# A change to a kernel

A Trainium2 kernel in Tile. Each change is traced through the code before it is run; then its result is given, and at the end why.

## The inputs

From the reference program:

~~~python
D_MODEL = 1024
BATCH = 1
SEQ = 256
DEPTH = 2
N_MIXERS = 2
N_RET_LAYERS = (DEPTH + 1) // 2
N_MLA_LAYERS = DEPTH // 2
MIX_WIDTH = D_MODEL
MEM_LEN = 256
MEM_HEADS = 4
MEM_HEAD_DIM = 64
MEM_WIDTH = MEM_HEADS * MEM_HEAD_DIM
TOK_WIDTH = MIX_WIDTH - MEM_WIDTH
RET_HEADS = 6
RET_DK = 128
RET_DV = TOK_WIDTH // RET_HEADS
RET_CHUNK = 128
RET_IN = 4 * TOK_WIDTH + MEM_WIDTH
MLA_HEADS = 6
MLA_NOPE = 64
MLA_ROPE = 32
MLA_DV = TOK_WIDTH // MLA_HEADS
MLA_Q_RANK = 256
MLA_KV_RANK = 128
MLA_IN = MLA_Q_RANK + MLA_KV_RANK + MLA_ROPE + MEM_WIDTH
MLA_SCALE = (MLA_NOPE + MLA_ROPE) ** -0.5
Q_BLOCK = 128
D_FF = 2816
FFN_RES_WEIGHT = 0.5
ROPE_THETA = 10000.0
NORM_EPS = 1e-6
MIX_WIDTH_2 = D_MODEL
ATTN_HEADS = 8
ATTN_HEAD_DIM = 64
ATTN_DIM = ATTN_HEADS * ATTN_HEAD_DIM
CONV_DIM = D_MODEL // 4
CONV_WIDTH = 3
POOL_WINDOWS = (2, 4, 8, 16)
N_POOL_GROUPS = len(POOL_WINDOWS)
POOL_DIM = D_MODEL // 4
POOL_GD = POOL_DIM // N_POOL_GROUPS
RMS_EPS = 1e-6
def setup_inputs(seed=0):
    out = dict(first_inputs(seed))
    for name, value in second_inputs(seed + 1).items():
        if name != "x":
            out[name + "_2"] = value
    return out
def setup_inputs(seed=0):
    import zlib
    import numpy as np
    out = dict(_drawn_inputs(seed))
    spreads = {}
    factors = {'mem_norm': 6.028,
     'ret_head_norm': 7.554,
     'mla_q_norm': 4.536,
     'mla_kv_norm': 3.075,
     'pool_scale_2': 3.431}
    for name, (base, spread) in spreads.items():
        noise = np.random.default_rng([zlib.crc32(name.encode()), seed]).standard_normal(out[name].shape)
        drawn = base * np.exp(spread * noise) if base else spread * noise
        out[name] = __import__('jax').numpy.asarray(drawn.astype(out[name].dtype))
    for name, factor in factors.items():
        out[name] = (out[name] * factor).astype(out[name].dtype)
    return out
~~~

## The kernel

This version passes the check below. Parts that the changes do not touch are left out, as marked.

~~~python
import math
from contextlib import ExitStack
import concourse.bass as bass
import concourse.tile as tile
from concourse import mybir
from concourse.masks import make_identity
from concourse._compat import with_exitstack
F32 = mybir.dt.float32
F32R = mybir.dt.float32r
BF16 = mybir.dt.bfloat16
I32 = mybir.dt.int32
AF = mybir.ActivationFunctionType
ALU = mybir.AluOpType
AX = mybir.AxisListType
PSUM = bass.MemoryType.PSUM
P = 128
D = 1024
KD = 8
S = 256
FF = 2816
NJ = FF // 256
EPS = 1e-6
NEG = -1.0e30
CH = 2048
# ... lines 25 to 31 stand in the diff
M2_ORDER = (3, 2, 0, 1)
@with_exitstack
def tile_kernel(ctx: ExitStack, tc: tile.TileContext, a: dict, out: bass.AP):
    nc = tc.nc
    V, A, G, TE = nc.vector, nc.scalar, nc.gpsimd, nc.tensor
    const = ctx.enter_context(tc.tile_pool(name="const", bufs=1))
    wraw = ctx.enter_context(tc.tile_pool(name="wraw", bufs=RAW))
    wsp = ctx.enter_context(tc.tile_pool(name="wsp", bufs=RING))
    st = ctx.enter_context(tc.tile_pool(name="st", bufs=6))
# ... lines 41 to 44 left out
    def f32(ap):
        return ap.bitcast(F32)
# ... lines 47 to 49 left out
    def add(key, parts, held=False):
        plan.append((key, parts, held))
    def plan_rows(key, w, lo, n, k0, nk, held=False):
        add(key, [((nk, n), 0, kpn(w)[:, k0:k0 + nk, lo:lo + n])], held)
# ... lines 54 to 56 left out
    def plan_gu(b, l, f, j):
        for hf in range(2):
            ks = slice(4 * hf, 4 * hf + 4)
            cs = slice(256 * j, 256 * j + 256)
# ... lines 61 to 87 left out
    def plan_ret():
        w = a["ret_w_in"][0]
        def blocks(name, lo):
            for hf in range(2):
                plan_rows(("ret", name, 0, hf), w, lo, 512, 4 * hf, 4)
            plan_rows(("ret", name, 1, 0), w, lo + 512, 256, 0, 8)
# ... lines 94 to 96 left out
        plan_rows(("ret", "qm"), w, 3072, 256, 0, 8)
        blocks("v", 1536)
        blocks("g", 2304)
        plan_out("ret_o", a["w_o"][0], RET_ORDER)
    def plan_mla():
        w = a["mla_w_in"][0]
# ... lines 103 to 112 stand in the diff
        for hf in range(2):
            plan_rows(("m2", "v", hf), w, 1024, 512, 4 * hf, 4)
        for name, lo in (("q0", 0), ("k0", 512), ("q1", 256), ("k1", 768),
                         ("p", 2304), ("c", 1792), ("h", 2048), ("b", 1536)):
            plan_rows(("m2", name), w, lo, 256, 0, 8)
# ... lines 118 to 146 left out
        for dims, pos, src in plan[i][1]:
# ... lines 148 to 156 left out
    def emit_unit():
# ... lines 158 to 166 left out
            split_t[i] = (where.tile([P, CH], F32R, tag="hi", name="hi", bufs=bufs),
                          where.tile([P, CH], F32R, tag="lo", name="lo", bufs=bufs))
        hi, lo = split_t[i]
# ... lines 170 to 172 left out
        cs = slice(c0, c1)
        A.copy(hi[:, cs], r[:, cs])
        V.tensor_tensor(out=lo[:, cs], in0=r[:, cs], in1=f32(hi[:, cs]), op=ALU.subtract)
# ... lines 176 to 184 left out
    def pump(units):
        cols = 1024 * units
        while cols > 0 and (cur["col"] or may_start()):
            emit_unit()
            cols -= cur["unit"]
    class Chunk:
        def __init__(self, key):
            i = cur["take"]
            assert plan[i][0] == key, (plan[i][0], key)
            cur["take"] += 1
            while cur["split"] <= i:
                assert cur["col"] or may_start(), key
                emit_unit()
            self.i, self.key = i, key
            self.hi, self.lo = split_t.pop(i)
            self.n = self.hi.shape[1]
        def free(self):
            released.add(self.i)
    def tform(po, xh, xl, k, t, ch, kk, cols, start, stop):
        ts = slice(P * t, P * t + P)
        if len(ch.hi.shape) == 4:
            wh = ch.hi[:, kk].rearrange("p s b -> p (s b)")
            wl = ch.lo[:, kk].rearrange("p s b -> p (s b)")
        else:
            wh, wl = ch.hi[:, kk, cols], ch.lo[:, kk, cols]
# ... lines 210 to 221 stand in the diff
        cs = slice(P * m, P * m + P)
        for k in range(KD):
            TE.matmul(po, lhsT=ch.hi[:, k, cs], rhs=xh[:, k, :], start=k == 0, stop=False)
            TE.matmul(po, lhsT=ch.hi[:, k, cs], rhs=xl[:, k, :], start=False, stop=False)
            TE.matmul(po, lhsT=ch.lo[:, k, cs], rhs=xh[:, k, :], start=False, stop=k == KD - 1)
    def out_part(acc, lh, ll, ch, k0, t, start, stop):
        ts = slice(P * t, P * t + P)
        cols = [slice(512 * n, 512 * n + 512) for n in range(2)]
        groups = [(n,) for n in range(2)] if stop else [(0, 1)]
        for ns in groups:
            for kk in range(ch.n):
# ... lines 233 to 237 left out
                for n in ns:
                    TE.matmul(acc[:, n, :], lhsT=lw, rhs=ch.hi[:, kk, cols[n]], start=False, stop=s1)
    def acc_tile(t):
        return psA.tile([P, 2, 512], F32, tag=f"acc{t}", name=f"acc{t}")
    def g_tile():
        return psG.tile([P, 512], F32, tag="g", name="g")
    def t_tile():
        return psT.tile([P, 512], F32, tag="tr", name="tr")
    def transpose(o, i):
        TE.transpose(o, i, ident[0:i.shape[0], 0:i.shape[0]])
    def split_to(hi, lo, src):
# ... lines 249 to 256 stand in the diff
    mhalf = const.tile([P, 8], F32, name="mhalf")
    gT = const.tile([P, KD, 25], F32, name="gT")
    sT = const.tile([P, 2, 16], F32, name="sT")
    cosr = const.tile([P, 2, 64], F32, name="cosr")
    sinr = const.tile([P, 2, 64], F32, name="sinr")
    cosm = const.tile([P, 2, 16], F32, name="cosm")
    sinm = const.tile([P, 2, 16], F32, name="sinm")
# ... lines 264 to 274 stand in the diff
        A.activation(junk, src, AF.Square, scale=1.0 / 32.0, accum_out=ms)
        return rsq(ms, name)
    def tx(t, src, gcol, xh, xl):
        ts = slice(P * t, P * t + P)
        for g in range(2):
            tr = t_tile()
            for i in range(4):
                k = 4 * g + i
                transpose(tr[:, P * i:P * i + P], src[:, P * k:P * k + P])
            tmp = txp.tile([P, 4, P], F32, tag="txtmp", name="txtmp", bufs=2)
            V.tensor_tensor(
                out=tmp, in0=tr.rearrange("p (k n) -> p k n", k=4),
                in1=gT[:, 4 * g:4 * g + 4, gcol:gcol + 1].to_broadcast([P, 4, P]), op=ALU.mult)
            split_to(xh[:, 4 * g:4 * g + 4, ts], xl[:, 4 * g:4 * g + 4, ts], tmp)
    def next_x(gcol):
        def fn(t):
# ... lines 291 to 296 stand in the diff
    def post(t, acc, weight, last=False):
        sc = math.sqrt(1.0 / (D * weight * weight))
        ms = st.tile([P, 2], F32, tag="ms2", name="ms2")
        m1 = st.tile([P, 1], F32, tag="m1", name="m1")
        r = st.tile([P, 1], F32, tag="rpost", name="rpost")
        fg = txp.tile([P, D], F32, tag="fg", name="fg", bufs=2)
        cols = [slice(512 * n, 512 * n + 512) for n in range(2)]
        for n in range(2):
            A.activation(junk[:, cols[n]], acc[:, n, :], AF.Square, scale=sc, accum_out=ms[:, n:n + 1])
            if n == 1:
                V.scalar_tensor_tensor(out=m1, in0=ms[:, 0:1], scalar=EPS / (weight * weight), in1=ms[:, 1:2],
# ... lines 308 to 317 left out
    def turn(src, nk, *dsts):
        n = src.shape[0]
        tr = t_tile()
        for k in range(nk):
            transpose(tr[:, n * k:n * k + n], src[:, P * k:P * k + P])
        tr = tr[:, 0:n * nk].rearrange("p (k r) -> p k r", k=nk)
        for dst, ks, rs in dsts:
# ... lines 325 to 328 left out
        A.dma_start(out=rows[0][0:12, :], in_=a["norm_g_2"].rearrange("l r d -> (l r) d"))
        for r0, n, src in ((CONV, 256, a["conv_w_2"].rearrange("l w c -> (l w) c")), (PSC, 256, a["pool_scale_2"]),
                           (QN, 256, a["mla_q_norm"]), (KVN, 128, a["mla_kv_norm"]),
                           (HN, 128, a["ret_head_norm"].rearrange("o h d -> (o h) d")),
                           (NS, D, a["mem_norm"].rearrange("(o d) -> o d", o=1))):
            A.dma_start(out=rows[1][r0:r0 + src.shape[0], 0:n], in_=src)
    def rest_of_rows():
        turn(rows[0][0:12, :], KD, (gT[:, :, 12:24], slice(0, KD), slice(0, 12)))
        turn(rows[1][0:NS + 1, :], KD, (sT, slice(0, 2), slice(0, NS)), (gT[:, :, 24:25], slice(0, KD), slice(NS, NS + 1)))
    with tc.tile_pool(name="pool0", bufs=1) as pool0:
# ... lines 339 to 341 left out
        A.dma_start(out=row, in_=a["norm_gains"].rearrange("l r d -> (l r) d"))
        emit_dma()
        nc.sync.dma_start(out=xs[1], in_=a["x"][0, P:S, :])
        emit_dma()
        V.memset(warm, 0.0)
# ... lines 347 to 352 stand in the diff
    def rope_tables(pool):
        A.dma_start(out=lgd, in_=a["ret_log_decay"].rearrange("o w h -> (o w h)").partition_broadcast(P))
        posi = pool.tile([P, 2], I32, name="posi", bufs=1)
        for t in range(2):
            A.dma_start(out=posi[:, t:t + 1], in_=a["positions"][0:1, P * t:P * t + P].rearrange("o p -> p o"))
        posf = pool.tile([P, 2], F32, name="posf", bufs=1)
        invf = pool.tile([P, 80], F32, name="invf", bufs=1)
        for i in range(64):
            G.memset(invf[:, i:i + 1], 1.0 / (10000.0 ** (2 * i / 128)))
# ... lines 362 to 369 stand in the diff
            magic = 12582912.0
            V.tensor_scalar(kk_, ang, 1.0 / TWO_PI, None, op0=ALU.mult)
            V.tensor_scalar(kk_, kk_, magic, None, op0=ALU.add)
            V.tensor_scalar(kk_, kk_, magic, None, op0=ALU.subtract)
            rem, parts = TWO_PI, []
            for _ in range(3):
                e = math.floor(math.log2(rem))
                c = math.floor(rem / 2.0 ** (e - 7)) * 2.0 ** (e - 7)
                parts.append(c)
                rem -= c
            parts.append(rem)
# ... lines 381 to 388 left out
            A.activation(sinm, ang[:, :, 64:80], AF.Sin)
            A.activation(cosr, kk_[:, :, 0:64], AF.Sin)
            A.activation(cosm, kk_[:, :, 64:80], AF.Sin)
        return rest
    def ffn(b, l, f, tx1, nxt, last=False, extra=None):
        row = 6 * l + (1 if f == 0 else 5)
        key = (b, l, f)
        with tc.tile_pool(name="ffn", bufs=2) as pool:
            cur["held"] = pool
            held.clear()
            load_pgain(row, b)
# ... lines 400 to 435 stand in the diff
                if j not in dc:
                    dc[j] = Chunk(("dn",) + key + (j,))
                if acc[t] is None:
                    acc[t] = acc_tile(t)
                out_part(acc[t], ah[j], al[j], dc[j], 0, t, j == 0, j == NJ - 1)
                if t == 1:
# ... lines 442 to 465 stand in the diff
                    load_rows()
# ... lines 467 to 481 stand in the diff
            dn(NJ - 3, 1, 0)
            dn(NJ - 2, 1, 0)
            if not last:
                nxt(0)
            dn(NJ - 1, 1, 0)
            post(1, acc[1], 0.5, last)
            cur["held"] = None
    def out_proj(key, mixh, mixl, order, nxt, before=None, fill=None):
        acc = [acc_tile(t) for t in range(2)]
        ch = [Chunk((key, order[0]))]
# ... lines 492 to 502 left out
        for i in range(1, 4):
            if i == 3:
                nxt(0)
                pump(4)
            out_part(acc[1], mixh, mixl, ch[i], 2 * order[i], 1, False, i == 3)
            ch[i].free()
        post(1, acc[1], 1.0)
        pump(4)
    class Memory:
        def __init__(self, l, pool, ep):
# ... lines 513 to 534 stand in the diff
        def kblk(self, m):
            if m == 0:
                self.c = Chunk(("mem", self.l, "k"))
                self.po = g_tile()
            block_s(self.po[:, S * m:S * m + S], self.c, m, self.h, self.lo)
            if m == 1:
                self.c.free()
                A.copy(self.kT, self.po.rearrange("p (m s) -> p m s", m=2))
    class MemAttn:
        def __init__(self, mem, qmT, scale, pool, tag, bufs, mixh, mixl):
            self.mem, self.qmT, self.scale, self.pool, self.tag, self.bufs = mem, qmT, scale, pool, tag, bufs
            self.mix = (mixh, mixl)
            self.p, self.pT = {}, {}
        def s(self, t):
            po = acc_tile(t)
            for pr in range(2):
                for e in range(2):
                    rs = slice(64 * e, 64 * e + 64)
                    TE.matmul(po[:, e, S * pr:S * pr + S], lhsT=self.qmT[rs, pr, P * t:P * t + P],
                              rhs=self.mem.kT[rs, pr, :], start=True, stop=True)
            nm = st.tile([P, 4], F32, tag="nm", name="nm")
            V.tensor_reduce(out=nm, in_=po.rearrange("p e (r s) -> p (e r) s", r=2), axis=AX.X, op=ALU.max)
            sc = self.scale[t]
            sm = st.tile([P, 4], F32, tag="sm", name="sm")
            if sc is None:
                V.tensor_scalar(nm, nm, -0.125, None, op0=ALU.mult)
                sc = 0.125
            else:
                V.tensor_scalar(nm, nm, sc, -1.0, op0=ALU.mult, op1=ALU.mult)
            p = self.pool.tile([P, 4, S], F32, tag=self.tag, name="mp", bufs=self.bufs)
            for h in range(4):
                A.activation(p[:, h, :], po[:, h // 2, S * (h % 2):S * (h % 2) + S], AF.Exp,
                             bias=nm[:, h:h + 1], scale=sc, accum_out=sm[:, h:h + 1])
            V.reciprocal(sm, sm)
            for h in range(4):
                V.tensor_scalar(p[:, h, :], p[:, h, :], sm[:, h:h + 1], None, op0=ALU.mult)
            self.p[t] = p
        def tr(self, t):
            p = self.p.pop(t)
            pT = self.pool.tile([P, 2, 4, P], F32, tag=self.tag, name="mpT", bufs=self.bufs)
            for m in range(2):
                q = t_tile()
                for h in range(4):
                    transpose(q[:, P * h:P * h + P], p[:, h, P * m:P * m + P])
                A.copy(pT[:, m], q.rearrange("p (h n) -> p h n", h=4))
            self.pT[t] = pT
        def o(self, t):
            pT = self.pT.pop(t)
            po = t_tile()
            for h in range(4):
                e, pr = h // 2, h % 2
                for m in range(2):
                    TE.matmul(po[64 * e:64 * e + 64, P * pr:P * pr + P],
                              lhsT=self.mem.v[:, m, P * pr + 64 * e:P * pr + 64 * e + 64],
                              rhs=pT[:, m, h, :], start=m == 0, stop=m == 1)
            ts = slice(P * t, P * t + P)
            split_to(self.mix[0][:, 6:8, ts], self.mix[1][:, 6:8, ts],
                     po[:, 0:2 * P].rearrange("p (k n) -> p k n", k=2))
    def retention(tx1, nxt):
        with tc.tile_pool(name="ret", bufs=1) as pool, ExitStack() as late:
# ... lines 595 to 601 left out
            qmT = pool.tile([P, 2, S], F32, name="qmT")
# ... lines 603 to 605 left out
            ep = early.enter_context(tc.tile_pool(name="ret_e", bufs=1))
            mem = Memory(0, pool, ep)
# ... lines 608 to 623 left out
            chunks, pos = {}, {}
# ... lines 625 to 640 left out
            def ev(name, b, t):
                po = pos.pop((name, b, t))
                nh, h0 = NH[b], H0[b]
                cs = slice(P * h0, P * h0 + P * nh)
                if name in "qk":
# ... lines 646 to 653 left out
                    G.tensor_tensor(out=qr[:, :, 0:64], in0=tcs[:, :, 0:64], in1=tsn[:, :, 64:128], op=ALU.subtract)
                    G.tensor_tensor(out=qr[:, :, 64:128], in0=tcs[:, :, 64:128], in1=tsn[:, :, 0:64], op=ALU.add)
                    def fin():
                        tr = t_tile()
                        for i in range(nh):
                            transpose(tr[:, P * i:P * i + P], qr[:, i, :])
                        dst = qT if name == "q" else kT
                        A.copy(dst[:, h0:h0 + nh, P * t:P * t + P],
                               tr[:, 0:P * nh].rearrange("p (h n) -> p h n", h=nh))
                    rope_q.append(fin)
                elif name == "v":
# ... lines 665 to 674 stand in the diff
            def sct(h):
                po = t_tile()
                for jt in range(2):
                    TE.matmul(po[:, S * jt:S * jt + S], lhsT=kT[:, h, P * jt:P * jt + P], rhs=qT[:, h, :],
                              start=True, stop=True)
                w = lp.tile([P, 2, S], F32, tag="sc", name="sc", bufs=6)
                d = dec.pop(h).rearrange("p b n -> p (b n)")
# ... lines 682 to 709 left out
            def ttok(t):
                for g in range(2):
                    tr = t_tile()
# ... lines 713 to 758 left out
            lp = late.enter_context(tc.tile_pool(name="ret_l", bufs=1))
            vt = [lp.tile([P, 768], F32, name=f"vt{t}") for t in range(2)]
            gs = [lp.tile([P, 768], F32, name=f"gs{t}") for t in range(2)]
# ... lines 762 to 773 left out
            ma = MemAttn(mem, qmT, rs8, pool, W4, NW4, None, None)
# ... lines 775 to 788 left out
            ma.tr(1)
            sct(4)
            sct(5)
            mixhl = pool.tile([P, 2, KD, S], F32R, tag="big", name="mixhl")
            mixh, mixl = mixhl[:, 0], mixhl[:, 1]
            mx["h"], mx["l"] = mixh, mixl
            ma.mix = (mixh, mixl)
            blk("g", 0, 0)
            ma.o(0)
            blk("g", 1, 0)
# ... lines 799 to 809 stand in the diff
            load_pgain(9, 0)
            early = ExitStack()
            qmT = pool.tile([P, 2, S], F32, name="qmT")
            qkT = pool.tile([P, 12, S], F32, name="qkT")
            qT, kT = qkT[0:96, 0:6], qkT[0:96, 6:12]
# ... lines 815 to 829 stand in the diff
            def cev(t):
                c = ep.tile([P, 416], F32, tag="c", name="c", bufs=2)
                A.activation(c, gps.pop("c"), AF.Copy, scale=rinv[t][:, 0:1])
                cs_[t] = c
                ms = st.tile([P, 2], F32, tag="msc", name="msc")
                A.activation(junk[:, 0:256], c[:, 0:256], AF.Square, scale=1.0 / 16.0, accum_out=ms[:, 0:1])
                A.activation(junk[:, 256:384], c[:, 256:384], AF.Square, scale=P ** -0.5, accum_out=ms[:, 1:2])
                r = rsq(ms, "rc")
# ... lines 838 to 848 left out
            def tcq(t):
                ts = slice(P * t, P * t + P)
                tr = t_tile()
# ... lines 852 to 859 left out
            def tqm(t):
                tr = t_tile()
# ... lines 862 to 865 left out
            def up(t):
# ... lines 867 to 878 left out
                for n in range(3):
                    o = akv[:, n, 0:384] if n < 2 else gkv[:, 0:384]
                    w = cu[1]
                    cs = slice(384 * n, 384 * n + 384)
# ... lines 883 to 922 left out
            def tqk(t):
                for src, dst in ((qf[t], qT), (kf[t], kT)):
                    for g in range(2):
                        tr = t_tile()
# ... lines 927 to 959 left out
            def so(t, hp):
                x = pT.pop((t, hp))
                po = t_tile()
                for e in range(2):
                    for m in range(2):
                        TE.matmul(po[:, P * e:P * e + P], lhsT=vt[m][:, 2 * hp + e, :], rhs=x[:, e, m, :],
                                  start=m == 0, stop=m == 1)
                ts = slice(P * t, P * t + P)
                split_to(mixh[:, 2 * hp:2 * hp + 2, ts], mixl[:, 2 * hp:2 * hp + 2, ts],
                         po[:, 0:2 * P].rearrange("p (k n) -> p k n", k=2))
            mem.load(0)
            mem.load(1)
            cmm(0)
            tx1()
# ... lines 974 to 982 stand in the diff
            qmblk(1)
# ... lines 984 to 1022 stand in the diff
            ch = {}
            def o_(i, t):
                c = MLA_ORDER[i]
                if i not in ch:
                    ch[i] = Chunk(("mla_o", c))
                out_part(acc[t], mixh, mixl, ch[i], 2 * c, t, i == 0, i == 3)
                if t == 1:
                    ch[i].free()
# ... lines 1031 to 1047 left out
            pump(3)
            o_(3, 1)
            post(1, acc[1], 1.0)
            pump(4)
    def mixer2(l, tx1, nxt):
        with tc.tile_pool(name="mix2", bufs=1) as pool:
            load_pgain(6 * l + 3, 1)
            qT = pool.tile([P, 4, S], F32, name="qT")
            kT = pool.tile([P, 4, S], F32, name="kT")
# ... lines 1057 to 1076 stand in the diff
                    G.affine_select(out=msk[:, c0:c0 + P], in_=msk[:, c0:c0 + P], compare_op=ALU.is_gt, fill=NEG,
                                    base=0, pattern=[[1, P]], channel_multiplier=-1)
                G.memset(bd, 0.0)
                for buf in (pad, s_a, s_b):
# ... lines 1081 to 1094 stand in the diff
                if not vc:
                    vc.extend(Chunk(("m2", "v", hf)) for hf in range(2))
                po = g_tile()
                block_t(po, t, vc)
                if t == 1:
                    for c in vc:
                        c.free()
                return po
            def vev(t, po):
                A.activation(vt[t], po, AF.Copy, scale=rinv[t][:, 0:1])
            def q0blk(t):
                if not qc:
                    qc.append(Chunk(("m2", "q0")))
                po = g_tile()[:, 0:256]
                block_t(po, t, qc)
                if t == 1:
                    qc[0].free()
                qsb[t] = pool.tile([P, 256], F32, tag="z", name="q0", bufs=3)
                V.tensor_scalar(qsb[t], po, rinv[t][:, 0:1], None, op0=ALU.mult)
            def tq0():
                tr = t_tile()
                for m in range(2):
# ... lines 1117 to 1130 stand in the diff
                c = Chunk(("m2", name))
                po = g_tile()
                for m in range(2):
                    block_s(po[:, S * m:S * m + S], c, m, xTh, xTl)
                c.free()
                return po.rearrange("p (m s) -> p m s", m=2)
            def scaled(name, dst, r=None):
                V.tensor_tensor(out=dst, in0=sblk(name), in1=bcn(rb if r is None else r), op=ALU.mult)
            zs, ls = {}, {}
            def zstep(i):
                po = acc_tile(i % 2)
                for e in range(2):
                    rs = slice(64 * e, 64 * e + 64)
                    TE.matmul(po[:, e, 0:256], lhsT=kT[rs, i, 0:P], rhs=qT[rs, i, :], start=True, stop=True)
                for e in range(2):
                    rs = slice(64 * e, 64 * e + 64)
# ... lines 1147 to 1168 stand in the diff
                z = zs.pop(i)
                po = t_tile()[:, 0:S]
                for e in range(2):
                    o = po[64 * e:64 * e + 64, :]
                    hs = slice(128 * i + 64 * e, 128 * i + 64 * e + 64)
# ... lines 1174 to 1179 stand in the diff
                G.tensor_tensor(out=s_b[:, 1, 2:f], in0=s_a[:, 1, 2:f], in1=s_a[:, 1, 0:f - 2], op=ALU.add)
                G.tensor_tensor(out=s_b[hi_, 0, 2:f], in0=s_a[hi_, 0, 2:f], in1=s_a[hi_, 0, 0:f - 2], op=ALU.add)
                G.tensor_copy(s_a[hi_, 0, :], s_b[hi_, 0, :])
                G.tensor_tensor(out=s_a[:, 1, 4:f], in0=s_b[:, 1, 4:f], in1=s_b[:, 1, 0:f - 4], op=ALU.add)
                G.tensor_tensor(out=s_b[hi_, 1, 8:f], in0=s_a[hi_, 1, 8:f], in1=s_a[hi_, 1, 0:f - 8], op=ALU.add)
                G.tensor_copy(s_a[hi_, 1, 16:f], s_b[hi_, 1, 16:f])
                G.tensor_tensor(out=s_a[:, :, 16:f], in0=s_a[:, :, 16:f], in1=rcnt, op=ALU.mult)
                G.tensor_tensor(out=s_a[:, :, 16:f], in0=s_a[:, :, 16:f], in1=pad[:, :, 16:f], op=ALU.subtract)
            def pool_maps():
                po = t_tile()
                for m in range(2):
                    TE.matmul(po[:, S * m:S * m + S], lhsT=bd[:, m, :], rhs=s_a[:, m, 16:f], start=True, stop=True)
                for m in range(2):
                    ps = sT[:, m, PSC + l:PSC + l + 1]
                    A.activation(mixh[:, 6 + m, :], po[:, S * m:S * m + S], AF.Copy, scale=ps)
                    V.scalar_tensor_tensor(out=mixl[:, 6 + m, :], in0=po[:, S * m:S * m + S], scalar=ps,
                                           in1=f32(mixh[:, 6 + m, :]), op0=ALU.mult, op1=ALU.subtract)
# ... lines 1197 to 1213 stand in the diff
            zstep(1)
# ... lines 1215 to 1237 stand in the diff
            for m in range(2):
                V.tensor_scalar(y[:, m, :], u[:, m, :], sT[:, m, cw + 2:cw + 3], None, op0=ALU.mult)
                for d in (1, 2):
                    V.scalar_tensor_tensor(out=y[:, m, d:S], in0=u[:, m, 0:S - d],
                                           scalar=sT[:, m, cw + 2 - d:cw + 3 - d], in1=y[:, m, d:S],
                                           op0=ALU.mult, op1=ALU.add)
            G.tensor_tensor(out=y, in0=y, in1=bcn(rb), op=ALU.mult)
# ... lines 1245 to 1247 left out
            split_to(mixh[:, 4:6, :], mixl[:, 4:6, :], u)
# ... lines 1249 to 1297 left out
~~~

## The check

Each version is built for the chip and then run in the instruction-level simulator with its race detector on. The run must end, and the outputs must be finite and agree with the reference within bounds. A version can fail by a data race, a semaphore race, a deadlock, NaN or inf, wrong values, a read of memory that it has not written, or a refusal by the build. The simulator fills memory that was never written with NaN and refuses most reads of bytes that still belong to an earlier tile. Tile gives a tile its slot at its first write; tiles of one tag take their slots in the order in which the code first writes them, while other ready work may be reordered; a deadlock over slots is found when the kernel is built.

## Change 1, to the kernel above

~~~diff
--- before.py
+++ after.py
@@ -25,7 +25,7 @@
 RING = 4
 RAW = 3
 HELD = 3
-UNIT = 1024
+NA = 3
 TWO_PI = 2.0 * math.pi
 RET_ORDER = (3, 0, 1, 2)
 MLA_ORDER = (3, 0, 1, 2)
@@ -103,10 +103,10 @@
         for hf in range(2):
             plan_rows(("mla", "c", hf), w, 0, 416, 4 * hf, 4)
         plan_rows(("mla", "qm"), w, 416, 256, 0, 8)
-        plan_rows(("mem", 1, "v"), a["mem_w_kv"][1], 256, 256, 0, 8)
+        plan_rows(("mem", 1, "k"), a["mem_w_kv"][1], 0, 256, 0, 8)
         plan_rows(("mla", "uq"), a["mla_w_uq"][0], 0, 576, 0, 2)
         plan_rows(("mla", "ukv"), a["mla_w_ukv"][0], 0, 1152, 0, 1)
-        plan_rows(("mem", 1, "k"), a["mem_w_kv"][1], 0, 256, 0, 8)
+        plan_rows(("mem", 1, "v"), a["mem_w_kv"][1], 256, 256, 0, 8)
         plan_out("mla_o", a["w_o"][1], MLA_ORDER)
     def plan_mix2(l):
         w = a["w_in_2"][l]
@@ -210,12 +210,14 @@
         TE.matmul(po, lhsT=xh[:, k, ts], rhs=wh, start=start, stop=False)
         TE.matmul(po, lhsT=xh[:, k, ts], rhs=wl, start=False, stop=False)
         TE.matmul(po, lhsT=xl[:, k, ts], rhs=wh, start=False, stop=stop)
-    def block_t(po, t, chunks, cols=slice(None), xh=None, xl=None):
+    def block_t(po, t, chunks, cols=slice(None), xh=None, xl=None, mid=None, at=3):
         xh, xl = (xTh, xTl) if xh is None else (xh, xl)
         n = sum(c.n for c in chunks)
         k = 0
         for c in chunks:
             for kk in range(c.n):
+                if mid and k == at:
+                    mid()
                 tform(po, xh, xl, k, t, c, kk, cols, k == 0, k == n - 1)
                 k += 1
     def block_s(po, ch, m, xh, xl):
@@ -249,8 +251,9 @@
         A.copy(hi, src)
         V.tensor_tensor(out=lo, in0=src, in1=f32(hi), op=ALU.subtract)
     xs = [const.tile([P, D], F32, name=f"x{t}") for t in range(2)]
-    xTh = const.tile([P, KD, S], F32R, name="xTh")
-    xTl = const.tile([P, KD, S], F32R, name="xTl")
+    xT = const.tile([P, KD, 2, S], F32R, name="xT")
+    xTh, xTl = xT[:, :, 0, :], xT[:, :, 1, :]
+    ones = const.tile([P, P], F32R, name="ones")
     junk = const.tile([P, D], BF16, name="junk")
     ident = const.tile([P, P], F32, name="ident")
     pgain = const.tile([P, D], F32, name="pgain")
@@ -264,11 +267,12 @@
     lgd = const.tile([P, 12], F32, name="lgd")
     CONV, PSC, QN, KVN, HN = 0, 6, 8, 9, 10
     rinv = [None, None]
+    rsq_at = [None]
     def rsq(ms, name):
         n = ms.shape[1]
         r = st.tile([P, 8], F32, tag="rsq", name=name, bufs=8)
         V.tensor_scalar(ms, ms, EPS, None, op0=ALU.add)
-        G.tensor_tensor(out=r[:, 0:n], in0=ms, in1=mhalf[:, 0:n], op=ALU.pow)
+        rsq_at[0] = G.tensor_tensor(out=r[:, 0:n], in0=ms, in1=mhalf[:, 0:n], op=ALU.pow)
         return r
     def x_stats(src, name="rinv"):
         ms = st.tile([P, 1], F32, tag="ms", name="ms")
@@ -291,6 +295,15 @@
             tx(t, xs[t], gcol, xTh, xTl)
             rinv[t] = x_stats(xs[t])
         return fn
+    def token_norms(pool):
+        po = t_tile()
+        rb = pool.tile([P, S], F32, tag="rb", name="rb", bufs=1)
+        for t in range(2):
+            dg = pool.tile([P, P], F32, tag="dg", name="dg", bufs=1)
+            V.tensor_scalar(dg, ident, rinv[t][:, 0:1], None, op0=ALU.mult)
+            TE.matmul(po[:, P * t:P * t + P], lhsT=f32(ones), rhs=dg, start=True, stop=True)
+        A.copy(rb, po[:, 0:S])
+        return rb
     def load_pgain(row, b):
         src = a["norm_gains" if b == 0 else "norm_g_2"].rearrange("l r d -> (l r) d")
         nc.sync.dma_start(out=pgain, in_=src[row, :].partition_broadcast(P))
@@ -347,6 +360,7 @@
         A.activation(warm, warm, AF.Silu)
         make_identity(nc, ident)
         G.memset(mhalf, -0.5)
+        G.memset(f32(ones), 1.0)
         with tc.high_priority():
             turn(row, KD, (gT[:, :, 0:12], slice(0, KD), slice(0, 12)))
             next_x(0)(0)
@@ -362,8 +376,8 @@
         for i in range(16):
             G.memset(invf[:, 64 + i:65 + i], 1.0 / (10000.0 ** (2 * i / 32)))
         def rest():
-            ang = pool.tile([P, 2, 80], F32, tag="sg", name="ang")
-            kk_ = pool.tile([P, 2, 80], F32, tag="sg", name="kk_")
+            ang = pool.tile([P, 2, 80], F32, tag="g", name="ang")
+            kk_ = pool.tile([P, 2, 80], F32, tag="g", name="kk_")
             V.tensor_copy(posf, posi)
             for t in range(2):
                 V.tensor_scalar(ang[:, t, :], invf, posf[:, t:t + 1], None, op0=ALU.mult)
@@ -400,36 +414,65 @@
             ah, al, av = {}, {}, {}
             gc, gp = {}, {}
             more = extra(pool) if extra else None
-            def gu_mm(j, t):
+            def gu_mm(j, t, mid=None):
                 if j not in gc:
                     gc[j] = [Chunk(("gu",) + key + (j, hf)) for hf in range(2)]
                 gp[j, t] = g_tile()
-                block_t(gp[j, t], t, gc[j])
+                block_t(gp[j, t], t, gc[j], mid=mid)
                 if t == 1:
                     for c in gc.pop(j):
                         c.free()
             def gu_ev(j, t):
                 po = gp.pop((j, t))
-                sg = pool.tile([P, 256], F32, tag="sg", name="sg")
+                if t == 0:
+                    av[j] = pool.tile([P, 2, S], F32, tag="v", name="av")
+                sg = pool.tile([P, 256], F32, tag="g", name="sg")
                 A.activation(sg, po[:, 0:256], AF.Silu, scale=rinv[t][:, 0:1])
-                v = pool.tile([P, 256], F32, tag="av", name="av", bufs=5)
-                V.scalar_tensor_tensor(out=v, in0=po[:, 256:512], scalar=rinv[t][:, 0:1], in1=sg,
+                V.scalar_tensor_tensor(out=av[j][:, t], in0=po[:, 256:512], scalar=rinv[t][:, 0:1], in1=sg,
                                        op0=ALU.mult, op1=ALU.mult)
-                av[j, t] = v
             def gu(j, t, units=3):
                 gu_mm(j, t)
                 gu_ev(j, t)
                 pump(units)
+            def parts(j, src):
+                ah[j] = pool.tile([P, 2, S], F32R, tag="ah", name="ah", bufs=NA)
+                al[j] = pool.tile([P, 2, S], F32R, tag="al", name="al", bufs=NA)
+                split_to(ah[j], al[j], src)
             def tr(j):
-                ah[j] = pool.tile([P, 2, S], F32R, tag="ah", name="ah", bufs=4)
-                al[j] = pool.tile([P, 2, S], F32R, tag="al", name="al", bufs=4)
+                v = av.pop(j)
                 p = t_tile()
                 for kk in range(2):
                     for t in range(2):
-                        transpose(p[:, S * kk + P * t:S * kk + P * t + P],
-                                  av[j, t][:, P * kk:P * kk + P])
-                split_to(ah[j], al[j], p.rearrange("p (k s) -> p k s", k=2))
-                del av[j, 0], av[j, 1]
+                        transpose(p[:, S * kk + P * t:S * kk + P * t + P], v[:, t, P * kk:P * kk + P])
+                parts(j, p.rearrange("p (k s) -> p k s", k=2))
+            def block(j, s, m):
+                po = (g_tile if s == 0 else t_tile)()
+                cs = slice(P * m, P * m + P)
+                for k in range(KD):
+                    c, kk = gc[j][k // 4], k % 4
+                    TE.matmul(po, lhsT=c.hi[:, kk, s, cs], rhs=xT[:, k].rearrange("p a n -> p (a n)"),
+                              start=k == 0, stop=False)
+                    TE.matmul(po[:, 0:S], lhsT=c.lo[:, kk, s, cs], rhs=xTh[:, k, :], start=False, stop=k == KD - 1)
+                return po
+            def gs(j, units=2):
+                gc[j] = [Chunk(("gu",) + key + (j, hf)) for hf in range(2)]
+                g = pool.tile([P, 2, S], F32, tag="g", name="g")
+                v = pool.tile([P, 2, S], F32, tag="v", name="v")
+                for m in range(2):
+                    po = block(j, 0, m)
+                    V.tensor_tensor(out=g[:, m], in0=po[:, 0:S], in1=po[:, S:2 * S], op=ALU.add)
+                    V.tensor_tensor(out=g[:, m], in0=g[:, m], in1=rb, op=ALU.mult)
+                    A.activation(g[:, m], g[:, m], AF.Silu)
+                    G.tensor_tensor(out=g[:, m], in0=g[:, m], in1=rb, op=ALU.mult)
+                    pump(units)
+                    po = block(j, 1, m)
+                    V.tensor_tensor(out=v[:, m], in0=po[:, 0:S], in1=po[:, S:2 * S], op=ALU.add)
+                    V.tensor_tensor(out=v[:, m], in0=v[:, m], in1=g[:, m], op=ALU.mult)
+                    if m == 1:
+                        for c in gc.pop(j):
+                            c.free()
+                    pump(units)
+                parts(j, v)
             acc = [None, None]
             dc = {}
             def dn(j, t, units=2):
@@ -442,24 +485,21 @@
                     dc.pop(j).free()
                 pump(units)
             gu_mm(0, 0)
-            if tx1:
-                tx1()
             gu_ev(0, 0)
-            gu(1, 0, 0)
+            gu_mm(1, 0, tx1)
+            gu_ev(1, 0)
             cur["unit"] = 1024
             gu(0, 1)
             gu(1, 1)
-            gu(2, 0)
+            rb = token_norms(pool)
+            gs(2)
             tr(0)
             tr(1)
-            gu(2, 1)
             for j in range(2):
                 dn(j, 0)
                 dn(j, 1)
             for j in range(3, NJ - 2):
-                gu(j, 0)
-                tr(j - 1)
-                gu(j, 1)
+                gs(j)
                 dn(j - 1, 0)
                 dn(j - 1, 1)
                 if more and j == 3:
@@ -467,15 +507,10 @@
                 if more and j == 4:
                     more()
                     rest_of_rows()
-            gu(NJ - 2, 0)
-            tr(NJ - 3)
-            gu(NJ - 2, 1)
+            gs(NJ - 2)
             cur["unit"] = 512
-            gu(NJ - 1, 0)
-            tr(NJ - 2)
-            gu(NJ - 1, 1, 4)
+            gs(NJ - 1)
             dn(NJ - 3, 0, 2)
-            tr(NJ - 1)
             dn(NJ - 2, 0, 2)
             dn(NJ - 1, 0, 0)
             post(0, acc[0], 0.5, last)
@@ -513,22 +548,22 @@
             self.l, self.ep = l, ep
             self.kT = pool.tile([P, 2, S], F32, name="mkT")
             self.v = pool.tile([P, 2, S], F32, name="mv")
-            self.h = ep.tile([P, KD, S], F32R, name="memTh")
-            self.lo = ep.tile([P, KD, S], F32R, name="memTl")
+            self.h = ep.tile([P, KD, S], F32R, tag="mixh", name="memTh")
+            self.lo = ep.tile([P, KD, S], F32R, tag="mixl", name="memTl")
             self.m = [None, None]
         def load(self, t):
             self.m[t] = txp.tile([P, D], F32, tag="fg", name="mem", bufs=2)
-            A.dma_start(out=self.m[t], in_=a["mem"][0, P * t:P * t + P, :])
+            (nc.sync if self.l == 0 else A).dma_start(out=self.m[t], in_=a["mem"][0, P * t:P * t + P, :])
         def norm(self, t):
             r = x_stats(self.m[t], "rmem")
             V.tensor_scalar(self.m[t], self.m[t], r[:, 0:1], None, op0=ALU.mult)
         def tx(self, t):
             tx(t, self.m[t], 24, self.h, self.lo)
-        def vblk(self, t):
+        def vblk(self, t, mid=None):
             if t == 0:
                 self.c = Chunk(("mem", self.l, "v"))
                 self.po = g_tile()
-            block_t(self.po[:, S * t:S * t + S], t, [self.c], xh=self.h, xl=self.lo)
+            block_t(self.po[:, S * t:S * t + S], t, [self.c], xh=self.h, xl=self.lo, mid=mid, at=6)
             if t == 1:
                 self.c.free()
                 A.copy(self.v, self.po.rearrange("p (m s) -> p m s", m=2))
@@ -665,10 +700,10 @@
                     A.activation(vt[t][:, cs], po, AF.Copy, scale=rinv[t][:, 0:1])
                 else:
                     A.activation(gs[t][:, cs], po, AF.Silu, scale=rinv[t][:, 0:1])
-            def blk(name, b, t):
+            def blk(name, b, t, units=4):
                 mm(name, b, t)
                 ev(name, b, t)
-                pump(4)
+                pump(units)
             def fin1():
                 rope_q.pop(0)()
             sc_ = {}
@@ -799,11 +834,13 @@
             yv(0)
             ma.o(1)
             ln(0)
-            blk("g", 0, 1)
+            blk("g", 0, 1, 0)
             yv(1)
-            blk("g", 1, 1)
+            blk("g", 1, 1, 0)
             ttok(0)
+            pump(2)
             ln(1)
+            pump(2)
             out_proj("ret_o", mixh, mixl, RET_ORDER, nxt, lambda t: t == 1 and ttok(1))
     def mla(tx1, nxt):
         with tc.tile_pool(name="mla", bufs=1) as pool, ExitStack() as late:
@@ -815,15 +852,15 @@
             vt = [pool.tile([P, 6, P], F32, name=f"vt{t}") for t in range(2)]
             ep = early.enter_context(tc.tile_pool(name="mla_e", bufs=1))
             cT = ep.tile([P, 2, 3, S], F32R, name="cT")
-            mem = Memory(1, pool, ep)
+            mem = Memory(1, pool, pool)
             cqm, cc, cu = [], [], []
             cs_, rq, rkv, qms = [None] * 2, [None] * 2, [None] * 2, [None] * 2
             gps = {}
-            def cmm(t):
+            def cmm(t, mid=None):
                 if not cc:
                     cc.extend(Chunk(("mla", "c", hf)) for hf in range(2))
                 gps["c"] = g_tile()[:, 0:416]
-                block_t(gps["c"], t, cc)
+                block_t(gps["c"], t, cc, mid=mid, at=6)
                 if t == 1:
                     for c in cc:
                         c.free()
@@ -974,9 +1011,8 @@
             cev(0)
             qmblk(0)
             mem.norm(0)
-            mem.tx(0)
             key_rope(0)
-            cmm(1)
+            cmm(1, lambda: mem.tx(0))
             cev(1)
             tcq(0)
             mem.norm(1)
@@ -984,39 +1020,40 @@
             key_rope(1)
             tqm(0)
             mem.tx(1)
-            mem.vblk(0)
             tcq(1)
+            mem.kblk(0)
             up(0)
-            mem.vblk(1)
             tqm(1)
             pump(4)
-            mem.kblk(0)
+            mem.kblk(1)
             up(1)
             tqk(0)
-            mem.kblk(1)
             pump(4)
             tqk(1)
             early.close()
             lp = late.enter_context(tc.tile_pool(name="mla_l", bufs=1))
-            mixh = lp.tile([P, KD, S], F32R, name="mixh")
-            mixl = lp.tile([P, KD, S], F32R, name="mixl")
-            ma = MemAttn(mem, qmT, [None, None], lp, "m4", 3, mixh, mixl)
+            ma = MemAttn(mem, qmT, [None, None], lp, "m4", 4, None, None)
             ma.s(0)
             s_(0, 0)
+            ma.s(1)
+            mem.vblk(0)
             s_(0, 1)
-            ma.s(1)
             ma.tr(0)
+            mixh = pool.tile([P, KD, S], F32R, tag="mixh", name="mixh")
+            mixl = pool.tile([P, KD, S], F32R, tag="mixl", name="mixl")
+            ma.mix = (mixh, mixl)
+            mem.vblk(1)
             st_(0, 0)
             s_(0, 2)
+            ma.tr(1)
+            ma.o(0)
             so(0, 0)
-            ma.o(0)
             st_(0, 1)
             s_(1, 0)
-            ma.tr(1)
+            ma.o(1)
             so(0, 1)
             st_(0, 2)
             s_(1, 1)
-            ma.o(1)
             so(0, 2)
             pump(4)
             acc = [acc_tile(t) for t in range(2)]
@@ -1057,20 +1094,17 @@
             vt = [pool.tile([P, 512], F32, name=f"vt{t}") for t in range(2)]
             mixh = pool.tile([P, KD, S], F32R, name="mixh")
             mixl = pool.tile([P, KD, S], F32R, name="mixl")
-            tri = pool.tile([P, P], F32, name="tri")
-            ones = pool.tile([P, P], F32, name="ones")
+            tri = pool.tile([P, P], F32R, name="tri")
             msk = pool.tile([P, 384], F32, name="msk")
             rcnt = pool.tile([P, 2, S], F32, name="rcnt")
             bd = pool.tile([P, 2, P], F32, name="bd")
             pad = pool.tile([P, 2, 16 + S], F32, name="pad")
             s_a = pool.tile([P, 2, 16 + S], F32, name="s_a")
             s_b = pool.tile([P, 2, 16 + S], F32, name="s_b")
-            rb = pool.tile([P, S], F32, name="rb")
             rb2 = pool.tile([P, S], F32, name="rb2")
             f = 16 + S
             def fixed():
-                G.memset(ones, 1.0)
-                G.affine_select(out=tri, in_=ones, compare_op=ALU.is_ge, fill=0.0, base=0,
+                G.affine_select(out=tri, in_=f32(ones), compare_op=ALU.is_ge, fill=0.0, base=0,
                                 pattern=[[-1, P]], channel_multiplier=1)
                 G.memset(msk, 0.0)
                 for c0 in (0, 256):
@@ -1081,14 +1115,12 @@
                     G.memset(buf[:, :, 0:16], 0.0)
                 for g in range(4):
                     rs = slice(64 * (g % 2), 64 * (g % 2) + 64)
-                    G.iota(rcnt[rs, g // 2, :], [[1, S]], base=1, channel_multiplier=0,
+                    G.memset(rcnt[rs, g // 2, 16:S], 0.5 ** (g + 1))
+                    G.iota(rcnt[rs, g // 2, 0:16], [[1, 16]], base=1, channel_multiplier=0,
                            allow_small_or_imprecise_dtypes=True)
-                    A.dma_start(out=bd[rs, g // 2, rs], in_=a["pool_w_2"][l, g])
-            def counts():
-                for g in range(4):
-                    rs = slice(64 * (g % 2), 64 * (g % 2) + 64)
-                    V.tensor_scalar(rcnt[rs, g // 2, :], rcnt[rs, g // 2, :], float(2 ** (g + 1)), None, op0=ALU.min)
-                V.reciprocal(rcnt, rcnt)
+                    G.tensor_scalar(rcnt[rs, g // 2, 0:16], rcnt[rs, g // 2, 0:16], float(2 ** (g + 1)), None,
+                                    op0=ALU.min)
+                    nc.sync.dma_start(out=bd[rs, g // 2, rs], in_=a["pool_w_2"][l, g])
             vc, qc = [], []
             qsb = [None, None]
             def vblk(t):
@@ -1117,14 +1149,6 @@
                     for t in range(2):
                         transpose(tr[:, S * m + P * t:S * m + P * t + P], qsb[t][:, P * m:P * m + P])
                 A.copy(qT[:, 0:2], tr.rearrange("p (m s) -> p m s", m=2))
-            def norms():
-                po = t_tile()
-                for t in range(2):
-                    dg = pool.tile([P, P], F32, tag="dg", name="dg", bufs=1)
-                    V.tensor_scalar(dg, ident, rinv[t][:, 0:1], None, op0=ALU.mult)
-                    TE.matmul(po[:, P * t:P * t + P], lhsT=ones, rhs=dg, start=True, stop=True)
-                A.copy(rb, po[:, 0:S])
-                G.tensor_tensor(out=rb2, in0=rb, in1=rb, op=ALU.mult)
             def bcn(r):
                 return r.unsqueeze(1).to_broadcast([P, 2, S])
             def sblk(name):
@@ -1147,22 +1171,29 @@
                     TE.matmul(po[:, e, 256:384], lhsT=kT[rs, i, P:2 * P], rhs=qT[rs, i, P:2 * P],
                               start=True, stop=True)
                 z = pool.tile([P, 2, 384], F32, tag="z", name="z", bufs=3)
-                w = pool.tile([P, 2, 384], F32, tag="w", name="w", bufs=3)
+                w = pool.tile([P, 2, 384], F32, tag="w", name="w", bufs=2)
                 V.scalar_tensor_tensor(out=z, in0=po[:, :, 0:384], scalar=0.125,
                                        in1=msk.unsqueeze(1).to_broadcast([P, 2, 384]), op0=ALU.mult, op1=ALU.add)
                 V.scalar_tensor_tensor(out=w, in0=z, scalar=-1.0, in1=z, op0=ALU.mult, op1=ALU.min)
                 A.activation(w, w, AF.Exp)
                 A.activation(w, w, AF.Ln, bias=1.0)
-                V.scalar_tensor_tensor(out=w, in0=z, scalar=0.0, in1=w, op0=ALU.max, op1=ALU.add)
                 zs[i], ls[i] = z, w
             def cstep(i):
                 z, w = zs.pop(i), ls.pop(i)
-                for e in range(2):
-                    po = t_tile()
-                    TE.matmul(po[:, 0:256], lhsT=tri, rhs=w[:, e, 0:256], start=True, stop=False)
-                    TE.matmul(po[:, 128:256], lhsT=ones, rhs=w[:, e, 256:384], start=False, stop=True)
-                    TE.matmul(po[:, 256:384], lhsT=tri, rhs=w[:, e, 256:384], start=True, stop=True)
-                    V.tensor_tensor(out=z[:, e, :], in0=z[:, e, :], in1=po[:, 0:384], op=ALU.subtract)
+                V.scalar_tensor_tensor(out=w, in0=z, scalar=0.0, in1=w, op0=ALU.max, op1=ALU.add)
+                wp = [pool.tile([P, 2, 384], F32R, tag=f"w{j}", name="wp", bufs=2 - j) for j in range(2)]
+                split_to(wp[0], wp[1], w)
+                ac = acc_tile(i % 2)
+                p0 = ac[:, 0, :].rearrange("p (e n) -> p e n", e=2)
+                p1 = ac[:, 1, 0:256].rearrange("p (e n) -> p e n", e=2)
+                for j in range(2):
+                    TE.matmul(p0, lhsT=tri, rhs=wp[j][:, :, 0:256], start=j == 0, stop=False)
+                for j in range(2):
+                    TE.matmul(p0[:, :, 128:256], lhsT=ones, rhs=wp[j][:, :, 256:384], start=False, stop=j == 1)
+                for j in range(2):
+                    TE.matmul(p1, lhsT=tri, rhs=wp[j][:, :, 256:384], start=j == 0, stop=j == 1)
+                V.tensor_tensor(out=z[:, :, 0:256], in0=z[:, :, 0:256], in1=p0, op=ALU.subtract)
+                V.tensor_tensor(out=z[:, :, 256:384], in0=z[:, :, 256:384], in1=p1, op=ALU.subtract)
                 A.activation(z, z, AF.Exp)
                 zs[i] = z
             def ostep(i):
@@ -1174,6 +1205,8 @@
                     TE.matmul(o, lhsT=vt[0][:, hs], rhs=z[:, e, 0:256], start=True, stop=False)
                     TE.matmul(o[:, P:S], lhsT=vt[1][:, hs], rhs=z[:, e, 256:384], start=False, stop=True)
                 split_to(mixh[:, i, :], mixl[:, i, :], po)
+            def counts():
+                V.reciprocal(rcnt[:, :, 0:16], rcnt[:, :, 0:16])
             def windows():
                 hi_ = slice(64, 128)
                 G.tensor_tensor(out=s_a[:, :, 1:f], in0=pad[:, :, 1:f], in1=pad[:, :, 0:f - 1], op=ALU.add)
@@ -1197,17 +1230,19 @@
             v0 = vblk(0)
             tx1()
             vev(0, v0)
-            fixed()
+            with tc.issue_after(rsq_at[0].ins):
+                fixed()
             q0blk(0)
             vev(1, vblk(1))
             pump(3)
             q0blk(1)
-            counts()
-            norms()
+            rb = token_norms(pool)
+            G.tensor_tensor(out=rb2, in0=rb, in1=rb, op=ALU.mult)
             pump(3)
             scaled("k0", kT[:, 0:2])
             tq0()
             pump(4)
+            tc.keep_in_program_order(A.preload_act_table_set("natural_log_exp_and_others"))
             zstep(0)
             scaled("q1", qT[:, 2:4])
             pump(4)
@@ -1215,23 +1250,24 @@
             scaled("k1", kT[:, 2:4])
             cstep(0)
             pump(4)
-            zstep(2)
+            counts()
             scaled("p", pad[:, :, 16:])
             windows()
+            zstep(2)
+            ostep(0)
             cstep(1)
-            ostep(0)
             pump(4)
-            zstep(3)
             gc = pool.tile([P, 2, S], F32, name="gc")
             scaled("c", gc, rb2)
+            zstep(3)
+            ostep(1)
             cstep(2)
-            ostep(1)
             pump(4)
             u = pool.tile([P, 2, S], F32, name="u")
             hv = sblk("h")
             V.tensor_tensor(out=u, in0=hv, in1=gc, op=ALU.mult)
+            ostep(2)
             cstep(3)
-            ostep(2)
             pump(4)
             y = gc
             cw = CONV + 3 * l
~~~

### Trace

1. The diff in order.
 - `UNIT` goes, `NA = 3` comes.
 - `plan_mla` swaps mem "k" and "v".
 - `block_t` gains `mid`, `at`.
 - `xTh`, `xTl` become views of one `xT`; `ones` becomes a const F32R tile, set by `G.memset(f32(ones), 1.0)`.
 - `rsq_at` records the pow instruction; `token_norms` uses one `tr` PSUM tile, `rb`, `dg`.
 - `rope_tables` moves `ang`, `kk_` to tag "g".
 - ffn: `av[j]` is one [P, 2, 256] tile of tag "v"; new `parts`, `block`, `gs`; tags "ah"/"al" drop from 4 to 3 buffers; `gs(2)` stands before `tr(0)`, `tr(1)`.
 - Memory: tags "mixh"/"mixl", sync DMA for layer 0, `mid` in `vblk`.
 - retention: pump counts.
 - mla: k before v, mix tiles in `pool` sharing memory's tags, "m4" at 4.
 - mixer2: F32R `tri`, short `rcnt` table, `norms` removed, `cstep` on split operands and acc tiles, steps reordered.

2. Does the plan order still match the takes in mla? The plan is c, qm, mem k, uq, ukv, mem v, mla_o. The calls are `cmm(0)`, `qmblk(0)`, then `mem.kblk(0)`, `up(0)` (uq, ukv as before), then `mem.vblk(0)`, then `o_`. The `Chunk` assert holds on the printed calls.

3. `xT` is [P, 8, 2, 256]. In `block`, `xT[:, k].rearrange("p a n -> p (a n)")` is 512 contiguous columns: columns 0..255 get hi·xh, 256..511 get hi·xl. The lo·xh matmul adds only to `po[:, 0:S]`. One matmul fills one 2 KiB bank exactly. The first has `start` at k = 0, and every later one accumulates on columns already written. The sum of the two halves is the three-term product. Vector reads `po` twice in one add, though: both inputs come from PSUM. The Trainium skill's PSUM page says a VectorE instruction may take at most one tensor input from PSUM, and that the chip reads a second as zeros with no error. So `V.tensor_tensor(out=g[:, m], in0=po[:, 0:S], in1=po[:, S:2 * S], ...)` breaks a rule of the chip. Whether the build refuses it or the simulator models the loss is not shown; it stays as a second candidate.

4. ffn slots of tag "v". The pool is `tc.tile_pool(name="ffn", bufs=2)` and neither "v" tile passes `bufs`, so there are two slots. First trips: `gu_ev(0, 0)` writes `av[0]`, slot 0. `gu_ev(1, 0)` writes `av[1]`, slot 1. `gu(0, 1)` and `gu(1, 1)` fill their t = 1 halves. Then `gs(2)` makes a third tile, first written by `V.tensor_tensor(out=v[:, m], in0=po[:, 0:S], in1=po[:, S:2 * S], op=ALU.add)` with m = 0. Who frees a slot? `av[0]` is last read by the transposes of `tr(0)`, and `av[1]` by those of `tr(1)`. Both stand after `gs(2)`.

5. Can the scheduler lift the transposes of `tr(0)` above the blocked write? They are on TensorE and need only `av[0]`, which is complete, and a destination from `t_tile()`. That tile has tag "tr". First writes within the tag keep program order: the tile of `token_norms`, then `block(2, 1, 0)`, then `block(2, 1, 1)`, then `tr(0)`. The tile of `token_norms` is freed by its `A.copy(rb, ...)`. `block(2, 1, 0)` then takes a slot, and its only reader is the blocked Vector add into `v[:, 0]`. `block(2, 1, 1)` takes another, and its reader writes `v[:, 1]` of the same unallocated tile. `tr(0)` needs a third slot.

6. How many "tr" slots exist? The pool line is left out, but the banks bound it. `acc_tile` is [P, 2, 512] fp32, 4 KiB, two banks, with tags `acc0` and `acc1`: at least 4 of 8 banks. That leaves 4 for "g" and "tr". Memory's `self.po = g_tile()` is held from its block 0 to its block 1, while `up` between them uses `gkv` in PSUM beside `akv`, and in retention and mla other g tiles are evacuated around it; the passing order has `mem.vblk(0)`, `up(0)`, `mem.vblk(1)`. The allocation of `gkv` is on a left-out line, yet its name, beside `akv`, and its 384-column PSUM use point to `g_tile`. If so, "g" likely has at least 2, and "tr" then has at most 2. With 3 "tr" slots the transposes could be lifted; with 2 they cannot.

7. The cycle with two slots: the write to v(2) waits for the release of `av[0]` or `av[1]`; that waits for `tr(0)` or `tr(1)`; those wait for a "tr" slot; both such slots wait for the Vector reads that write v(2). No other instruction reads those PSUM tiles or frees a "v" slot. The earlier code had `bufs=5` on "av" and transposed 0 and 1 after `gu(2, 0)`, exactly five live tiles; here three are live on two slots.

8. Is the same pattern harmless later? For j = 3, v(2) is released by `parts(2, v)`, and from then on each `gs(j)` ends with `parts`, so two slots suffice. Tag "ah" with 3: order 2, 0, 1; `dn(0)`, `dn(1)` free two before `gs(3)`. At the tail ah[8], ah[9], ah[10] are live together, three on three. Only the entry at `gs(2)` fails.

9. `mid` hooks: `gu_mm(1, 0, tx1)` runs `tx1` at k = 3 while the g tile is open; its transposes write other banks, and it fills the t = 1 columns of `xT`, which `gu_mm(1, 0)` does not read. When `tx1` is None, `if mid` skips it. `cmm(1, ...)` runs `mem.tx(0)` after `mem.norm(0)`, so its source is ready.

10. mla tags: `mixh` takes the single slot of `memTh`. Its first write comes with `ma.o(0)` or `so(0, 0)`, after `mem.vblk(1)`, the last reader. "m4" at 4: p(0), p(1), pT(0), pT(1); no fifth. This closes.

11. mixer2 `cstep`: "w0" has 2 buffers, "w1" 1. The p0 group starts once in bank 0 over 512 columns, p1 once in bank 1; the `ones` term adds onto written columns. `ones` is written at start-up, before any `token_norms`. `rcnt` columns 16.. are 0.5^(g+1), the reciprocal of the window, and 0..15 are inverted by `counts()` before `windows()`. Values close.

12. Weighing: the slot cycle at `gs(2)` occurs in the first ffn on every schedule that keeps the tag order, and is found while the kernel is built. The two-PSUM-input add is a hardware-rule fault that could be refused when the instruction is made, which would come earlier; the printed lines do not show such a refusal. Left-out lines could also still name `UNIT`. The forecast is a deadlock over the "v" and "tr" slots.

Verdict before the run: it deadlocks (chance of passing: 8 in 100).

### Result

The version was refused by the build.

~~~text
AssertionError: tensor_tensor: in0 and in1 cannot both be in PSUM; an instruction reads at most one non-scalar input from PSUM (copy one to SBUF first)
  line 1331, in kernel: tile_kernel(tc, args, out)
  line 1291, in tile_kernel: ffn(0, 0, 0, second(next_x(0)), n_, extra=rope_tables)
  line 495, in ffn: gs(2)
  line 463, in gs: V.tensor_tensor(out=g[:, m], in0=po[:, 0:S], in1=po[:, S:2 * S], op=ALU.add)
~~~

## Trying a fix

Step 3 found it: at line 463, in0 and in1 are both halves of one PSUM `po`; the add into `v` repeats the slip. A repair must bring one half to SBUF first. Steps 4 to 7 name a slot cycle at `gs(2)` behind it; `tr(0)` moves ahead.

~~~diff
--- before.py
+++ after.py
@@ -461,5 +461,6 @@
                 for m in range(2):
                     po = block(j, 0, m)
-                    V.tensor_tensor(out=g[:, m], in0=po[:, 0:S], in1=po[:, S:2 * S], op=ALU.add)
+                    A.copy(g[:, m], po[:, S:2 * S])
+                    V.tensor_tensor(out=g[:, m], in0=po[:, 0:S], in1=g[:, m], op=ALU.add)
                     V.tensor_tensor(out=g[:, m], in0=g[:, m], in1=rb, op=ALU.mult)
                     A.activation(g[:, m], g[:, m], AF.Silu)
@@ -467,5 +468,6 @@
                     pump(units)
                     po = block(j, 1, m)
-                    V.tensor_tensor(out=v[:, m], in0=po[:, 0:S], in1=po[:, S:2 * S], op=ALU.add)
+                    A.copy(v[:, m], po[:, S:2 * S])
+                    V.tensor_tensor(out=v[:, m], in0=po[:, 0:S], in1=v[:, m], op=ALU.add)
                     V.tensor_tensor(out=v[:, m], in0=v[:, m], in1=g[:, m], op=ALU.mult)
                     if m == 1:
@@ -493,6 +495,6 @@
             gu(1, 1)
             rb = token_norms(pool)
+            tr(0)
             gs(2)
-            tr(0)
             tr(1)
             for j in range(2):
~~~

Each add now reads one PSUM half and one SBUF half, and the copies use space that `g` and `v` already own. With `tr(0)` first, `av[0]` can leave its slot before `v` of `gs(2)` needs one, so the two "v" slots hold `av[1]` and `v`; tags "ah" and "al" still need three. The risk lies in later parts that the build never reached, mla and mixer2 above all, and in unseen space totals. A pass is likelier than not. Chance of passing: 66 in 100.

The patched version passed the check.

The run confirms that the two adds, each now with one SBUF input, are accepted and give values within bounds; the patched version was not run on a chip. The patch cures the fault. The try's "must bring one half to SBUF first" is too strong: the product of `hi` and `xTl` could also accumulate into `po[:, 0:S]`, as in `block_s`, which leaves no second half to add. The `tr(0)` hunk was not tested alone, leans on step 6's guess at left-out PSUM lines, and gives up running `gs(2)` ahead of `tr(0)`. `bufs=3` on both "v" tiles would instead give `v` of `gs(2)` a third slot, for 2 KiB more per partition; that was not tried.

## Why change 1 failed

A VectorE instruction takes at most one tensor input from PSUM; the Trainium skill's PSUM page states it, and for `tensor_tensor` the builder asserts it as the instruction is made, before slots are allocated. Before the change, `gu_ev` read PSUM through a single tensor input: `in0=po[:, 256:512]` went with `in1=sg`, an SBUF tile, and the scalar came from `rinv`.

On a chip. The build refuses this version, so no program exists and nothing reaches a chip.

The trace in hindsight. Step 3 quoted the faulty line and the rule, then put it second because no refusal was shown. Step 12 even noted that such a refusal "would come earlier", and still ranked the slot cycle first. That ranking was the false step: the build reaches this check before it gives out any slot, so even a certain cycle could not have been the first failure.

The deadlock of steps 4 to 7 was never run by itself. Two "v" slots against three live tiles follow from the printed `bufs=2`, but the two "tr" slots rest on an inference about `gkv`. Step 12's "on every schedule that keeps the tag order" was too strong for that. The patched version puts `tr(0)` ahead of `gs(2)`, so it lacks the order in question and neither confirms nor refutes the cycle.

The bank count for `acc0` and `acc1` in step 6 and the `ah` count in step 8 hold.

To carry over. When a change adds a two-tensor Vector instruction, trace each input to the pool that made it; for `tensor_tensor`, two inputs in PSUM are refused as the instruction is made, which ranks ahead of any slot deadlock found later in the build.
